# A change to a kernel

A Trainium2 kernel in Tile. Each change is traced through the code before it is run; then its result is given, and at the end why.

## The inputs

From the reference program:

~~~python
D_MODEL = 1024
BATCH = 1
SEQ = 512
DEPTH = 2
CONV_CH = D_MODEL // 2
CONV_GROUPS = 8
CONV_WIDTH = 31
MLA_HEADS = 8
QK_NOPE = 64
QK_ROPE = 32
V_HEAD = 64
Q_LORA = 384
KV_LORA = 256
ROPE_THETA = 10000.0
Q_BLOCK = 128
MIX_WIDTH = CONV_CH + MLA_HEADS * V_HEAD
IN_COLS = 2 * CONV_CH + Q_LORA + KV_LORA + QK_ROPE
POOL_WINDOWS = (2, 4, 8, 16)
POOL_GROUPS = len(POOL_WINDOWS)
POOL_GROUP = D_MODEL // POOL_GROUPS
D_FF = 2816
FFN_CONV = 3
EPS = 1e-6
N_EVEN = (DEPTH + 1) // 2
N_ODD = DEPTH // 2
kernel_name = "hybrid_conv_mla_pool_convffn"
_drawn_inputs = setup_inputs
def setup_inputs(seed: int = 0) -> dict:
    key = jax.random.key(seed)
    ks = iter(jax.random.split(key, 40))
    f32 = jnp.float32
    def nrm(shape, fan_in):
        return jax.random.normal(next(ks), shape, f32) * (fan_in ** -0.5)
    def gain(shape):
        return 1.0 + 0.02 * jax.random.normal(next(ks), shape, f32)
    def bias(shape):
        return 0.02 * jax.random.normal(next(ks), shape, f32)
    x = jax.random.normal(next(ks), (BATCH, SEQ, D_MODEL), f32)
    offsets = jax.random.randint(next(ks), (BATCH, 1), 0, 1024, dtype=jnp.int32)
    positions = offsets + jnp.arange(SEQ, dtype=jnp.int32)[None, :]
    E, O, L = N_EVEN, N_ODD, DEPTH
    return {
        "x": x,
        "positions": positions,
        "norm_mix_e": gain((E, D_MODEL)),
        "w_in": nrm((E, D_MODEL, IN_COLS), D_MODEL),
        "conv_w": nrm((E, CONV_WIDTH, CONV_CH), CONV_WIDTH),
        "conv_b": bias((E, CONV_CH)),
        "conv_ln_g": gain((E, CONV_CH)),
        "conv_ln_b": bias((E, CONV_CH)),
        "q_norm_g": gain((E, Q_LORA)),
        "w_uq": nrm((E, Q_LORA, MLA_HEADS * (QK_NOPE + QK_ROPE)), Q_LORA),
        "kv_norm_g": gain((E, KV_LORA)),
        "w_ukv": nrm((E, KV_LORA, MLA_HEADS * (QK_NOPE + V_HEAD)), KV_LORA),
        "w_out": nrm((E, MIX_WIDTH, D_MODEL), MIX_WIDTH),
        "norm_mix_o": gain((O, D_MODEL)),
        "pool_w": nrm((O, POOL_GROUPS, POOL_GROUP, POOL_GROUP), POOL_GROUP),
        "pool_scale": gain((O, D_MODEL)),
        "norm_ffn": gain((L, D_MODEL)),
        "w_up": nrm((L, D_MODEL, 2 * D_FF), D_MODEL),
        "ffn_conv_w": nrm((L, FFN_CONV, D_FF), FFN_CONV),
        "ffn_conv_b": bias((L, D_FF)),
        "w_down": nrm((L, D_FF, D_MODEL), D_FF),
        "final_norm": gain((D_MODEL,)),
    }
def setup_inputs(seed=0):
    import zlib
    import numpy as np
    out = dict(_drawn_inputs(seed))
    spreads = {}
    factors = {'norm_mix_e': 5.066,
     'conv_b': 15.982,
     'conv_ln_g': 71.815,
     'conv_ln_b': 81.901,
     'q_norm_g': 8.0,
     'kv_norm_g': 8.0,
     'norm_mix_o': 36.251,
     'pool_scale': 41.488,
     'norm_ffn': 13.082,
     'ffn_conv_b': 19.75,
     'final_norm': 20.335}
    for name, (base, spread) in spreads.items():
        noise = np.random.default_rng([zlib.crc32(name.encode()), seed]).standard_normal(out[name].shape)
        drawn = base * np.exp(spread * noise) if base else spread * noise
        out[name] = __import__('jax').numpy.asarray(drawn.astype(out[name].dtype))
    for name, factor in factors.items():
        out[name] = (out[name] * factor).astype(out[name].dtype)
    return out
~~~

## The kernel

This version passes the check below.

~~~python
import math
from contextlib import ExitStack
import concourse.bass as bass
import concourse.tile as tile
from concourse import mybir
from concourse._compat import with_exitstack
F32 = mybir.dt.float32
F32R = mybir.dt.float32r
I32 = mybir.dt.int32
AF = mybir.ActivationFunctionType
ALU = mybir.AluOpType
AX = mybir.AxisListType
P = 128
S = 512
DM = 1024
KD = DM // P
DFF = 2816
NF = DFF // P
HEADS = 8
CW = 31
EPS = 1e-6
SCALE = 1.0 / math.sqrt(96.0)
NEG = -3.0e36
WINDOWS = (2, 4, 8, 16)
BIG = 1.5 * 2.0**23
HUGE = 1.5 * 2.0**34
TURN_LIMIT = 0.4999999
RSQRT_MAGIC = float(0x5F3759DF)
C_NE, C_CB, C_LG, C_LB, C_QG, C_KG, C_NO, C_PS, C_NF, C_FN = 0, 8, 12, 16, 20, 23, 25, 33, 41, 57
C_CW = 65
C_FW = C_CW + CW * 4
C_FB = C_FW + 2 * 3 * NF
N_COL = C_FB + 2 * NF
WARM = 40
PE_TAPS = 16
W_PAD, T_PAD, R_PAD = 48, 80, 184
GLU, LAT, BLK, END = 3, 4, 2, 0
@with_exitstack
def kernel_body(
    ctx: ExitStack,
    tc: tile.TileContext,
    xT: bass.AP,
    pos: bass.AP,
    cols: bass.AP,
    w_in0: bass.AP,
    w_in1: bass.AP,
    w_uq: bass.AP,
    w_ukv: bass.AP,
    w_out: bass.AP,
    pool_w: bass.AP,
    w_up: bass.AP,
    w_down: bass.AP,
    turns: bass.AP,
    squares: bass.AP,
    mask: bass.AP,
    bands: bass.AP,
    out: bass.AP,
):
    nc = tc.nc
    act, dve, pool, pe = nc.scalar, nc.vector, nc.gpsimd, nc.tensor
    p_c = ctx.enter_context(tc.tile_pool(name="consts", bufs=1))
    p_x = ctx.enter_context(tc.tile_pool(name="resid", bufs=KD))
    p_w = ctx.enter_context(tc.tile_pool(name="weights", bufs=3))
    p_t = ctx.enter_context(tc.tile_pool(name="temps", bufs=8))
    p_s = ctx.enter_context(tc.tile_pool(name="small", bufs=16))
    p_d = ctx.enter_context(tc.tile_pool(name="bounce", bufs=1, space=bass.MemoryType.DRAM))
    p_ps = ctx.enter_context(tc.tile_pool(name="psum", bufs=6, space=bass.MemoryType.PSUM))
    count = [0]
    def uid(s):
        count[0] += 1
        return f"{s}{count[0]}"
    def bank():
        return p_ps.tile([P, S], F32, tag="ps", name=uid("ps"))
    def aux(tag="aux"):
        return p_ps.tile([P, S], F32, tag=tag, bufs=1, name=uid(tag))
    def temp():
        return p_t.tile([P, 2 + S], F32, tag="t", name=uid("t"))[:, :S]
    def small(n=4, dt=F32):
        return p_s.tile([P, 8], dt, tag=f"s{dt}", name=uid("s"))[:, :n]
    def split(dst, src):
        i = act.copy(dst[0], src)
        dve.tensor_tensor(dst[1], src, dst[0].bitcast(F32), op=ALU.subtract)
        return i
    def split_scaled(dst, src, scale):
        act.activation(dst[0], src, AF.Copy, scale=scale)
        dve.scalar_tensor_tensor(
            dst[1], src, scale, dst[0].bitcast(F32), op0=ALU.mult, op1=ALU.subtract
        )
    def mm3(ps, a, b, start, stop):
        pe.matmul(ps, a[0], b[0], start=start, stop=False)
        pe.matmul(ps, a[0], b[1], start=False, stop=False)
        pe.matmul(ps, a[1], b[0], start=False, stop=stop)
    def pair(t, lo=0, hi=S):
        if isinstance(t, tuple):
            return t[0][:, lo:hi], t[1][:, lo:hi]
        return t[:, 0, lo:hi], t[:, 1, lo:hi]
    def halves(pl, tag, n, bufs):
        hl = [[pl.tile([P, S], F32R, tag=tag + i, bufs=bufs, name=uid(tag + i)) for _ in range(n)]
              for i in "hl"]
        return list(zip(*hl))
    def part(w, i, n=P):
        return w[0][:, i * n : (i + 1) * n], w[1][:, i * n : (i + 1) * n]
    def rows_of(t, a, b):
        return t[a:b, 0, :], t[a:b, 1, :]
    stream = (
        [(w_in0[k], 512) for k in range(KD)]
        + [(w_in1[m], 1024) for m in (4, 5, 6, 7, 8, 9, 0, 1, 2, 3)]
        + [(w_uq[0], 768), (w_ukv[0], 1024), (w_ukv[1], 1024)]
        + [(w_uq[i], 768) for i in (1, 2, 3)]
        + [(w_out[i], 1024) for i in (0, 1, 2, 4, 5, 6, 3, 7)]
    )
    for l in range(2):
        if l:
            stream += [(pool_w[i], 1024) for i in range(2)]
        stream += [(w_up[2 * NF * l + i], 1024) for i in range(2 * NF)]
        stream += [(w_down[NF * l + i], 1024) for i in range(NF)]
    raws, ready = [], []
    p_w.tile([P, W_PAD], F32, tag="pad", bufs=1, name="w_pad")
    given = [0]
    def fetch():
        src, n = stream[len(raws)]
        raw = p_w.tile([P, 1024], F32, tag="raw", name=uid("raw"))[:, :n]
        nc.sync.dma_start(raw, src)
        raws.append(raw)
    def prepare():
        i = len(ready)
        if i == len(raws):
            fetch()
        n = stream[i][1]
        hi = p_w.tile([P, 1024], F32R, tag="hi", name=uid("hi"))[:, :n]
        lo = p_w.tile([P, 1024], F32R, tag="lo", name=uid("lo"))[:, :n]
        copied = split((hi, lo), raws[i])
        raws[i] = None
        ready.append((hi, lo))
        return copied
    def weights(ahead=1):
        given[0] += 1
        while len(ready) < min(given[0] + ahead, len(stream)):
            prepare()
        w = ready[given[0] - 1]
        ready[given[0] - 1] = None
        return w
    idle = p_c.tile([P, P], mybir.dt.bfloat16, name="idle")
    dve.memset(idle, 0.0)
    p_t.tile([P, T_PAD], F32, tag="pad", bufs=1, name="t_pad")
    misc = p_s.tile([P, 24], F32, tag="misc", bufs=1, name="misc")
    spare, floor, q_scale = misc[:, 0:1], misc[:, 4:8], misc[:, 8:12]
    mv = misc[:, 12:20].rearrange("p (a b) -> p a b", b=2)
    dve.memset(spare, 1.0)
    act.activation(spare, spare, AF.Copy)
    ps = bank()
    for _ in range(WARM):
        pe.matmul(ps[:, :P], idle, idle, start=True, stop=True)
    col = p_c.tile([P, N_COL], F32, name="col")
    nc.sync.dma_start(col[:, :C_CW], cols[:, :C_CW])
    def c(i):
        return col[:, i : i + 1]
    sq = p_c.tile([P, 3, P], F32, name="sq")
    ident, ones, fold_kr = sq[:, 0, :], sq[:, 1, :], sq[:, 2, :]
    causal = p_c.tile([P, S], F32, name="causal")
    held = []
    def behind(i):
        held[:] = [i]
    def rsqrt(v, n=4):
        t, y, w = small(n, I32), small(n), small(n)
        dve.tensor_scalar(t, v.bitcast(I32), 1, None, op0=ALU.logical_shift_right)
        dve.tensor_scalar(
            y.bitcast(I32), t, -1.0, RSQRT_MAGIC, op0=ALU.mult, op1=ALU.add
        )
        for _ in range(3):
            dve.tensor_tensor(w, y, y, op=ALU.mult)
            dve.scalar_tensor_tensor(w, w, -0.5, v, op0=ALU.mult, op1=ALU.mult)
            last = dve.scalar_tensor_tensor(y, w, 1.5, y, op0=ALU.add, op1=ALU.mult)
        behind(last)
        return y
    class Squares:
        def __init__(self, n, engine=None):
            self.n, self.parts, self.engine = n, [], engine or pool
        def add(self, src, last=False):
            t = p_t.tile([P, S], F32, tag="sqr", bufs=3, name=uid("sqr"))
            act.activation(t, src, AF.Square)
            if self.parts and not last:
                self.engine.tensor_tensor(self.parts[0], self.parts[0], t, op=ALU.add)
            else:
                self.parts.append(t)
    def rstd(stats, blocks=range(4), floor=None, keep=None):
        ps = aux()
        nb = len(blocks)
        v = small(nb * len(stats))
        for k, st in enumerate(stats):
            for i, b in enumerate(blocks):
                at = 2 * (nb * k + i)
                for n, t in enumerate(st.parts):
                    pe.matmul(
                        ps[:, at : at + 2], t[:, b * P : (b + 1) * P], ones[:, 0:2],
                        start=n == 0, stop=n == len(st.parts) - 1,
                    )
            cols_of = ps[:, 2 * nb * k : 2 * nb * (k + 1) : 2]
            vk = v[:, nb * k : nb * (k + 1)]
            if floor is None:
                dve.tensor_scalar(vk, cols_of, 1.0 / st.n, EPS, op0=ALU.mult, op1=ALU.add)
            else:
                dve.scalar_tensor_tensor(
                    vk, cols_of, 1.0 / st.n, floor, op0=ALU.mult, op1=ALU.add
                )
        if keep is not None:
            dve.tensor_scalar(keep, v, EPS, None, op0=ALU.mult)
        return rsqrt(v, nb * len(stats))
    def spread_bank(r, blocks=2, tag="aux"):
        ps = aux(tag)
        for i in range(blocks):
            d = p_t.tile([P, P], F32, tag="diag", bufs=3, name=uid("d"))
            dve.tensor_scalar(d, ident, r[:, i : i + 1], None, op0=ALU.mult)
            pe.matmul(ps[:, i * P : (i + 1) * P], ones, d, start=True, stop=True)
        return ps[:, : blocks * P]
    def spread(r, dst):
        act.copy(dst, spread_bank(r, 4))
    def rows_tile():
        return p_t.tile([P, S], F32, tag="rows", bufs=2, name=uid("rows"))
    p_pad = tc.alloc_tile_pool(name="pad", bufs=1, side="right")
    p_pad.tile([P, R_PAD], F32, name="pad")
    p_m = tc.alloc_tile_pool(name="mixer", bufs=1, side="left", reuse_waits="tile")
    p_xg = tc.alloc_tile_pool(name="xg0", bufs=KD, side="right", reuse_waits="tile")
    def xg_tiles(pl):
        return halves(pl, "xg", KD, KD)
    x = []
    xg = xg_tiles(p_xg)
    stat = Squares(DM)
    for k in range(KD):
        xk = p_x.tile([P, S], F32, tag="x", name=uid("x"))
        nc.sync.dma_start(xk, xT[k * P : (k + 1) * P, :])
        x.append(xk)
        fetch()
        if k < 3:
            opened = prepare()
        split_scaled(pair(xg[k]), xk, c(C_NE + k))
    nc.sync.dma_start(sq, squares)
    nc.sync.dma_start(col[:, C_CW:], cols[:, C_CW:])
    pos_i = p_t.tile([P, 64], I32, tag="rope_i", bufs=1, name="pos_i")
    nc.sync.dma_start(pos_i, pos)
    dig = p_t.tile([P, 6], F32, tag="rope_d", bufs=1, name="dig")
    nc.sync.dma_start(dig, turns)
    nc.sync.dma_start(causal, mask)
    ah = p_t.tile([P, 64], F32R, tag="rope_h", bufs=1, name="ah")
    rt = temp().rearrange("p (j t) -> p j t", t=64)
    pr, rd = (
        p_m.tile([P, 2, S], F32, tag="k", bufs=2, name=uid("rope"))
        .rearrange("p a b -> p (a b)")[:, :640].rearrange("p (j t) -> p j t", t=64)
        for _ in range(2)
    )
    ang, al, yt, yc, rr = (rt[:, i, :] for i in range(5))
    trig = rt[:, 5:8, :]
    ctab = [p_m.tile([P, S], F32, name=f"ctab{e}") for e in range(2)]
    ktab = p_m.tile([P, S], F32, tag="q", bufs=3, name="ktab")
    def fold(v, r, m):
        dve.tensor_scalar(r, v, m, -m, op0=ALU.add, op1=ALU.add)
        dve.tensor_tensor(v, v, r, op=ALU.subtract)
    def rotary():
        dve.tensor_copy(yt, pos_i)
        dve.tensor_scalar(ang, yt, dig[:, 0:1], None, op0=ALU.mult)
        dve.tensor_copy(ah, ang)
        dve.tensor_tensor(al, ang, ah.bitcast(F32), op=ALU.subtract)
        for j in range(5):
            d = dig[:, 1 + j : 2 + j]
            dve.tensor_scalar(pr[:, 2 * j, :], ah.bitcast(F32), d, None, op0=ALU.mult)
            dve.tensor_scalar(pr[:, 2 * j + 1, :], al, d, None, op0=ALU.mult)
        fold(pr, rd, HUGE)
        fold(pr, rd, BIG)
        dve.tensor_reduce(yt, pr.rearrange("p j t -> p t j"), axis=AX.X, op=ALU.add)
        fold(yt, rr, BIG)
        dve.tensor_scalar(yc, yt, 0.25, None, op0=ALU.add)
        fold(yc, rr, BIG)
        for v in (yt, yc):
            dve.tensor_scalar(v, v, -TURN_LIMIT, TURN_LIMIT, op0=ALU.max, op1=ALU.min)
        for i, (v, s) in enumerate(((yc, 1.0), (yt, -1.0), (yt, 1.0))):
            act.activation(trig[:, i, :], v, AF.Sin, scale=s * 2.0 * math.pi)
        bounce = p_d.tile([64, S], F32, name="rope_rows")
        for g, i in enumerate((0, 0, 1, 2)):
            nc.sync.dma_start(
                bounce[g * 16 : (g + 1) * 16, :].rearrange("f (b t) -> (f b) t", b=8),
                trig[:, i, :],
            )
        pool.memset(ctab[0][0:64, :], 1.0)
        pool.memset(ctab[1][64:128, :], 1.0)
        nc.sync.dma_start(ctab[0][64:128, :], bounce)
        nc.sync.dma_start(ctab[1][0:64, :], bounce)
        nc.sync.dma_start(ktab[0:64, :], bounce)
        nc.sync.dma_start(ktab[64:128, :], bounce)
    with tc.issue_after(opened.ins):
        for k in range(KD):
            stat.add(x[k])
    acc4 = [bank() for _ in range(4)]
    for k in range(KD):
        w = weights(2)
        for m in range(4):
            mm3(acc4[m], part(w, m), pair(xg[k]), k == 0, k == KD - 1)
        if k == 5:
            r0 = rstd([stat], keep=floor)
    rows0 = rows_tile()
    spread(r0, rows0)
    rotary()
    def project():
        w = weights()
        ps = bank()
        for k in range(KD):
            mm3(ps, part(w, k), pair(xg[k]), k == 0, k == KD - 1)
        return ps
    u, ys, work, pe_work = [], [], [], []
    def conv(m):
        cw = C_CW + CW * m
        side = p_m.tile([P, S], F32, tag="side", bufs=4, name=uid("side"))
        ys.append(side)
        st = {}
        def open_acc():
            st["acc"] = aux("conv")
            act.activation(
                st["acc"], u[m][:, CW - 1 : CW - 1 + S], AF.Identity,
                bias=c(C_CB + m), scale=c(cw + CW - 1),
            )
        def pe_tap(j):
            if j == 0:
                st["acc"] = aux()
            d = p_m.tile([P, P], F32, tag="tapped", bufs=4, name=uid("tap"))
            pool.tensor_scalar(d, ident, c(cw + j), None, op0=ALU.mult)
            pe.matmul(st["acc"], d, u[m][:, j : j + S], start=j == 0, stop=j == PE_TAPS - 1)
        def tap(j):
            while m == 3 and pe_work:
                pe_work.pop(0)()
            if not st:
                open_acc()
            i = dve.scalar_tensor_tensor(
                st["acc"], u[m][:, j : j + S], c(cw + j), st["acc"],
                op0=ALU.mult, op1=ALU.add,
            )
            if held:
                tc.add_manual_dep(
                    i.ins, held.pop().ins.name,
                    mybir.DependencyInfo(
                        mybir.DependencyClass.NoSync, mybir.DependencyReason.DATA
                    ),
                    reason="background",
                )
        def close():
            bias = c(C_CB + m) if m == 3 else 0.0
            act.activation(side, st["acc"], AF.Identity, bias=bias, scale=1.0)
        n_pe = PE_TAPS if m == 3 else 0
        pe_work.extend((lambda j=j: pe_tap(j)) for j in range(n_pe))
        work.extend((lambda j=j: tap(j)) for j in range(n_pe, CW if m == 3 else CW - 1))
        work.append(close)
    def pump(nd, np_=0):
        for _ in range(min(np_, len(pe_work))):
            pe_work.pop(0)()
        for _ in range(min(nd, len(work))):
            work.pop(0)()
    def glu(ps_a, ps_g):
        t = temp()
        dve.tensor_tensor(t, ps_g, rows0, op=ALU.mult)
        s = temp()
        act.activation(s, t, AF.Sigmoid)
        if len(u) == 3:
            act.activation(spare, s[:, 0:1], AF.Exp)
        dve.tensor_tensor(s, s, rows0, op=ALU.mult)
        ut = p_m.tile([P, 640], F32, tag="u", bufs=4, name=uid("u"))[:, : CW - 1 + S]
        pool.memset(ut[:, : CW - 1], 0.0)
        dve.tensor_tensor(ut[:, CW - 1 :], ps_a, s, op=ALU.mult)
        u.append(ut)
        conv(len(u) - 1)
    def s4():
        return p_m.tile([P, 2, S], F32R, tag="s4", bufs=8, name=uid("s4"))
    glu(acc4[0], acc4[1])
    glu(acc4[2], acc4[3])
    def latent(n, gain, width):
        parts, stat = [], Squares(width, dve)
        for m in range(n):
            ps = project()
            parts.append(s4())
            split_scaled(pair(parts[m]), ps, c(gain + m))
            stat.add(ps)
            pump(LAT)
        return parts, stat
    cq, stat_q = latent(3, C_QG, 384)
    ckv, stat_kv = latent(2, C_KG, 256)
    ps = project()
    dve.tensor_tensor(ktab, ktab, rows0, op=ALU.mult)
    kt = temp()
    dve.tensor_tensor(kt, ps, ktab, op=ALU.mult)
    r = rstd([stat_q, stat_kv], floor=floor)
    r_q, r_kv = r[:, 0:4], r[:, 4:8]
    dve.tensor_scalar(q_scale, r_q, SCALE, None, op0=ALU.mult)
    for _ in range(2):
        ps_a = project()
        pump(GLU)
        ps_g = project()
        glu(ps_a, ps_g)
        pump(GLU)
    p_xg.release()
    p_a = tc.alloc_tile_pool(name="attn", bufs=1, side="right", reuse_waits="tile")
    keys = [p_m.tile([P, 2, S], F32, tag="k", bufs=2, name=f"keys{i}") for i in range(2)]
    def keys_of(hp):
        ps = bank()
        for k in range(2):
            mm3(ps, part(wk, k * 4 + hp), pair(ckv[k]), k == 0, k == 1)
        if hp == 0:
            spread(r_kv, rows_kv)
        ks = keys[hp % 2]
        for e in range(2):
            a, b = e * 64, e * 64 + 64
            dve.tensor_tensor(ks[a:b, e, :], ps[a:b, :], rows_kv[a:b, :], op=ALU.mult)
    qs, probs, pts, sums, att = {}, {}, {}, {}, []
    wq = [None]
    def queries(h):
        e = h % 2
        if e == 0:
            wq[0] = weights()
        ps = bank()
        for k in range(3):
            mm3(ps, part(wq[0], e * 3 + k), pair(cq[k]), k == 0, k == 2)
        q = p_m.tile([P, S], F32, tag="q", bufs=3, name=uid("q"))
        dve.tensor_tensor(q, ps, ctab[e], op=ALU.mult)
        qs[h] = q
    def scores(h):
        q, key = qs.pop(h), keys[h // 2 % 2][:, h % 2, :]
        pb = p_a.tile([P, 1280], F32, tag="prob", bufs=3, name=uid("prob"))
        mx, nb, ls = small(), small(), small()
        blocks, at = [], 0
        for i in range(4):
            w = (i + 1) * P
            ps = bank()
            pe.matmul(ps[:, :w], q[:, i * P : (i + 1) * P], key[:, :w], start=True, stop=True)
            p = pb[:, at : at + w]
            at += w
            dve.tensor_tensor_reduce(
                out=p, in0=ps[:, :w], in1=causal[:, S - w :], scale=1.0,
                scalar=-3.0e38, op0=ALU.add, op1=ALU.max, accum_out=mx[:, i : i + 1],
            )
            blocks.append(p)
            if i % 2:
                two = slice(i - 1, i + 1)
                dve.scalar_tensor_tensor(
                    nb[:, two], mx[:, two], -1.0, q_scale[:, two], op0=ALU.mult, op1=ALU.mult
                )
                for n in (i - 1, i):
                    act.activation(
                        blocks[n], blocks[n], AF.Exp, bias=nb[:, n : n + 1],
                        scale=q_scale[:, n : n + 1], accum_out=ls[:, n : n + 1],
                    )
            pump(BLK, i % 2)
        dve.reciprocal(ls, ls)
        for i in range(4):
            act.activation(blocks[i], blocks[i], AF.Copy, scale=ls[:, i : i + 1])
        probs[h] = blocks
        sums[h] = ls[:, 3:4]
    def transposes(h):
        blocks = probs.pop(h)
        pt = p_a.tile([P, 1280], F32, tag="pt", bufs=2, name=uid("pt"))
        at, views = 0, []
        for js in ((0,), (1, 3), (2,)):
            ps = bank()
            n = 0
            for j in js:
                views.append((j, pt[:, at + n : at + n + S - j * P]))
                for i in range(j, 4):
                    pe.transpose(ps[:, n : n + P], blocks[i][:, j * P : (j + 1) * P], ident)
                    n += P
            act.copy(pt[:, at : at + n], ps[:, :n])
            at += n
        pts[h] = [v for _, v in sorted(views, key=lambda v: v[0])]
    def values(h):
        hp, e = h // 2, h % 2
        if e == 0:
            att.append(s4())
        ps = bank()
        for j, pt in enumerate(pts.pop(h)):
            pe.matmul(
                ps[:, j * P :], vals[j][:, hp * P : (hp + 1) * P], pt,
                start=j == 0, stop=j == 3,
            )
        a = e * 64
        split(rows_of(att[hp], a, a + 64), ps[a : a + 64, :])
    rows_kv = rows_tile()
    queries(0)
    queries(1)
    ps = bank()
    pe.matmul(ps, fold_kr, kt, start=True, stop=True)
    for ks in keys:
        act.copy(ks[64:128, 0, :], ps[64:128, :])
        act.copy(ks[0:64, 1, :], ps[0:64, :])
    wk = weights()
    keys_of(0)
    wv = weights()
    vals = []
    for j in range(4):
        ps = bank()
        for k in range(2):
            mm3(ps, pair(ckv[k], j * P, (j + 1) * P), part(wv, k, S), k == 0, k == 1)
        v = p_a.tile([P, S], F32, tag="v", bufs=4, name=uid("v"))
        act.activation(v, ps, AF.Copy, scale=r_kv[:, j : j + 1])
        vals.append(v)
    for h in range(HEADS):
        scores(h)
        if h % 2 == 0 and h + 2 < HEADS:
            keys_of(h // 2 + 1)
        if h >= 1:
            transposes(h - 1)
        if h + 2 < HEADS:
            queries(h + 2)
        if h >= 2:
            values(h - 2)
        pump(END)
    pump(200, 200)
    accs = []
    def half(mp, ts, ks, first, w):
        if first and ks[0] == 0:
            accs.extend((bank(), bank()))
        for k in ks:
            for m in range(2):
                mm3(
                    accs[2 * mp + m], part(w, k * 2 + m), pair(ts[k]),
                    first and k == 0, not first and k == 3,
                )
    last_sum = sums[HEADS - 1]
    values(HEADS - 2)
    w0 = weights()
    half(0, att, (0, 1, 2), True, w0)
    transposes(HEADS - 1)
    act.activation(spare, last_sum, AF.Silu)
    w1 = weights()
    half(1, att, (0, 1, 2), True, w1)
    yts = []
    for i in range(4):
        ps = aux(("aux", "conv")[i % 2])
        for m in range(4):
            pe.transpose(ps[:, m * P : (m + 1) * P], ys[m][:, i * P : (i + 1) * P], ident)
        st = p_s.tile([P, 6], F32, tag="bn", bufs=2, name=uid("bn"))
        dve.bn_stats(out=st, in_=ps)
        dve.bn_aggr(out=mv[:, i, :], in_=st)
        yn = temp()
        act.copy(yn, ps)
        yts.append(yn)
    values(HEADS - 1)
    half(0, att, (3,), True, w0)
    half(1, att, (3,), True, w1)
    v = small()
    dve.tensor_scalar(v, mv[:, :, 1], EPS, None, op0=ALU.add)
    r_ln = rsqrt(v)
    for i in range(4):
        dve.tensor_scalar(
            yts[i], yts[i], mv[:, i, 0:1], r_ln[:, i : i + 1],
            op0=ALU.subtract, op1=ALU.mult,
        )
    us = []
    w2 = weights()
    for m in range(4):
        if m % 2 == 0:
            half(2, att, (m, m + 1), True, w2)
        ps = aux(("aux", "conv")[m % 2])
        for i in range(4):
            pe.transpose(ps[:, i * P : (i + 1) * P], yts[i][:, m * P : (m + 1) * P], ident)
        t = temp()
        act.activation(t, ps, AF.Silu, bias=c(C_LB + m), scale=c(C_LG + m))
        um = s4()
        split(pair(um), t)
        us.append(um)
    p_a.release()
    p_xg = tc.alloc_tile_pool(name="xg1", bufs=KD, side="right", reuse_waits="tile")
    xg = xg_tiles(p_xg)
    stat = Squares(DM)
    def residual(ps, m, gain, scale=None, apart=False):
        if scale is None:
            dve.tensor_tensor(x[m], ps, x[m], op=ALU.add)
        else:
            dve.scalar_tensor_tensor(x[m], ps, scale, x[m], op0=ALU.mult, op1=ALU.add)
        apart = apart and m == KD - 1
        if apart:
            stat.add(x[m], last=True)
        if gain is not None:
            split_scaled(pair(xg[m]), x[m], c(gain + m))
        if not apart:
            stat.add(x[m])
    ws = [weights(0), weights(0), weights(0)]
    for k in range(4):
        for m in range(6):
            mm3(accs[m], part(ws[m // 2], k * 2 + m % 2), pair(us[k]), False, k == 3)
    for m in range(6):
        residual(accs[m], m, C_NF)
    half(3, att, range(4), True, weights())
    half(3, us, range(4), False, weights())
    for m in (6, 7):
        residual(accs[m], m, C_NF)
    p_m.release()
    p_g = tc.alloc_tile_pool(name="gate", bufs=NF, side="left", reuse_waits="tile")
    def gslots(n):
        return halves(p_g, "g", n, NF)
    def up(layer):
        rows = rows_tile()
        fw = C_FW + layer * 3 * NF
        gs, slots = [], gslots(NF)
        def gate(f, pu, pv):
            ut = p_t.tile([P, 2 + S], F32, tag="t", name=uid("t"))
            pool.memset(ut[:, 0:2], 0.0)
            dve.tensor_tensor(ut[:, 2 : 2 + S], pu, rows, op=ALU.mult)
            a = temp()
            act.activation(
                a, ut[:, 2 : 2 + S], AF.Identity,
                bias=c(C_FB + layer * NF + f), scale=c(fw + 2 * NF + f),
            )
            for j in range(2):
                dve.scalar_tensor_tensor(
                    a, ut[:, j : j + S], c(fw + j * NF + f), a, op0=ALU.mult, op1=ALU.add
                )
            act.activation(a, a, AF.Silu)
            b = temp()
            dve.tensor_tensor(b, pv, rows, op=ALU.mult)
            dve.tensor_tensor(b, a, b, op=ALU.mult)
            split(pair(slots[f]), b)
            gs.append(slots[f])
        wu, wv = weights(), weights()
        pu, pv = bank(), bank()
        for k in range(KD):
            mm3(pu, part(wu, k), pair(xg[k]), k == 0, k == KD - 1)
            mm3(pv, part(wv, k), pair(xg[k]), k == 0, k == KD - 1)
        held = [(pu, pv)]
        for f in range(1, NF):
            pu = project()
            if f == 2:
                spread(r, rows)
            pv = project()
            held.append((pu, pv))
            if f == 1:
                r = rstd([stat])
            else:
                while held:
                    gate(len(gs), *held.pop(0))
        return gs
    def down(gs, gain):
        nonlocal stat
        stat = Squares(DM)
        ws = {}
        for m in range(KD):
            if m == KD - 1 and gain is None:
                return last_down(gs, ws)
            ps = bank()
            for f in range(NF):
                n = m * NF + f
                if n % 8 == 0:
                    ws[n // 8] = weights()
                mm3(ps, part(ws[n // 8], n % 8), pair(gs[f]), f == 0, f == NF - 1)
            residual(ps, m, gain, apart=True)
            if gain is None:
                act.activation(x[m], x[m], AF.Copy, scale=c(C_FN + m))
    def last_down(gs, ws):
        m, H = KD - 1, S // 2
        done = p_t.tile([P, S], F32, tag="sqr", bufs=3, name=uid("sqr"))
        stat.parts.append(done)
        def finish(h, rows):
            a, b = h * H, (h + 1) * H
            copy = temp()[:, :H]
            act.copy(copy, rows)
            os = [t for pair_ in gslots(2) for t in pair_]
            for lo, eng, queue in (
                (0, dve, nc.sync), (6, pool, nc.scalar), (2, dve, nc.sync), (4, dve, nc.sync)
            ):
                o = os.pop(0).bitcast(F32).rearrange("p (m t) -> p m t", t=H)
                r = rows if eng is dve else copy
                for k in range(2):
                    eng.tensor_tensor(o[:, k, :], x[lo + k][:, a:b], r, op=ALU.mult)
                queue.dma_start(
                    out[lo * P : (lo + 2) * P, a:b].rearrange("(m p) t -> p m t", p=P), o
                )
        def last_rstd():
            v, y, w = small(2), small(2), small(2)
            for i in range(2):
                ps = (rest[i])[:, 0:2]
                pe.matmul(ps, done[:, (2 + i) * P : (3 + i) * P], ones[:, 0:2], start=False, stop=True)
                dve.tensor_scalar(
                    v[:, i : i + 1], ps[:, 0:1], 1.0 / DM, EPS, op0=ALU.mult, op1=ALU.add
                )
            act.activation(y, v, AF.Sqrt)
            dve.reciprocal(y, y)
            dve.tensor_tensor(w, y, y, op=ALU.mult)
            dve.scalar_tensor_tensor(w, w, -0.5, v, op0=ALU.mult, op1=ALU.mult)
            dve.scalar_tensor_tensor(y, w, 1.5, y, op0=ALU.add, op1=ALU.mult)
            return y
        for h in range(2):
            a, b = h * H, (h + 1) * H
            ps = bank()
            for f in range(NF):
                n = m * NF + f
                if n // 8 not in ws:
                    ws[n // 8] = weights()
                g = pair(gs[f], a, b)
                mm3(ps[:, :H], part(ws[n // 8], n % 8), g, f == 0, f == NF - 1)
                if h and f == 2:
                    r = rstd([stat], (0, 1))
                if h and f == 9:
                    finish(0, spread_bank(r))
                if h and f == 12:
                    rest = [aux(t) for t in ("aux", "conv")]
                    for i in range(2):
                        pe.matmul(
                            rest[i][:, 0:2], stat.parts[0][:, (2 + i) * P : (3 + i) * P],
                            ones[:, 0:2], start=True, stop=False,
                        )
            xm = x[m][:, a:b]
            dve.tensor_tensor(xm, ps[:, :H], xm, op=ALU.add)
            dve.tensor_tensor(done[:, a:b], xm, xm, op=ALU.mult)
            act.activation(xm, xm, AF.Copy, scale=c(C_FN + m))
            if h == 0:
                act.activation(spare, xm[:, 0:1], AF.Sqrt, scale=0.0)
        finish(1, spread_bank(last_rstd()))
    gs = up(0)
    down(gs, C_NO)
    firsts, mids = gslots(2), gslots(2)
    raw = p_w.tile([P, 1024], F32, tag="raw", name="band_raw")
    nc.sync.dma_start(raw, bands[:, 0:1024])
    for i in range(2):
        split(firsts[i], raw[:, i * S : (i + 1) * S])
    for i in range(2):
        raw = p_w.tile([P, 1024], F32, tag="raw", name=uid("band_raw"))[:, :768]
        nc.sync.dma_start(raw, bands[:, 1024 + 768 * i : 1792 + 768 * i])
        for n in range(2):
            act.copy(mids[i][n][:, :384], raw[:, n * 384 : (n + 1) * 384])
    zs, zps, zslots = [], [], gslots(8)
    for h in range(2):
        w = weights()
        for i in range(4):
            ps = aux("conv") if (h, i) == (0, 3) else bank()
            for g in range(2):
                for k in range(2):
                    mm3(
                        ps[:, g * 256 : (g + 1) * 256],
                        pair(xg[4 * h + 2 * g + k], i * P, (i + 1) * P),
                        part(w, 2 * g + k, 256), k == 0, k == 1,
                    )
            zps.append((i, ps))
            if (h, i) == (0, 2):
                r = rstd([stat])
            if (h, i) >= (0, 2):
                while zps:
                    i, ps = zps.pop(0)
                    z = zslots[len(zs)]
                    split_scaled(pair(z), ps, r[:, i : i + 1])
                    zs.append(z)
    stat = Squares(DM)
    p_xg.release()
    p_xg = tc.alloc_tile_pool(name="xg2", bufs=KD, side="right", reuse_waits="tile")
    xg = xg_tiles(p_xg)
    for m in range(KD):
        g, h = m // 2, m // 4
        ps = bank()
        for i in (0, 2, 1, 3):
            z = pair(zs[4 * h + i], (m % 4) * P, (m % 4 + 1) * P)
            q0 = min(i * P, 256)
            o = ps[:, q0 : q0 + 256]
            if i == 0:
                b, b_lo = part(firsts[g // 2], g % 2, 256)
            else:
                b0 = 0 if i == 3 else P
                b = mids[g // 2][g % 2][:, b0 : b0 + 256]
            pe.matmul(o, z[0], b, start=i == 0, stop=False)
            pe.matmul(o, z[1], b, start=False, stop=i == 3)
            if i == 0:
                pe.matmul(o, z[0], b_lo, start=False, stop=False)
        residual(ps, m, C_NF + KD, c(C_PS + m))
    gs = up(1)
    down(gs, None)
    p_xg.release()
    p_pad.release()
    p_g.release()
def layout(inputs):
    import numpy as np
    a = {k: np.asarray(v) for k, v in inputs.items()}
    f32 = np.float32
    def tiles(w, n=1024):
        return np.ascontiguousarray(w.reshape(-1, P, n))
    def by_col(w):
        K, M = w.shape
        return w.reshape(K // P, P, M // P, P).transpose(2, 1, 0, 3)
    o = {}
    o["xT"] = np.ascontiguousarray(a["x"][0].T)
    o["pos"] = np.ascontiguousarray(np.tile(a["positions"].reshape(8, 64), (16, 1)))
    cols = [
        v.reshape(-1, P)
        for v in (
            a["norm_mix_e"], a["conv_b"], a["conv_ln_g"], a["conv_ln_b"], a["q_norm_g"],
            a["kv_norm_g"], a["norm_mix_o"], a["pool_scale"], a["norm_ffn"], a["final_norm"],
            a["conv_w"][0].T.reshape(4, P, CW).transpose(0, 2, 1), a["ffn_conv_w"],
            a["ffn_conv_b"],
        )
    ]
    o["cols"] = np.ascontiguousarray(np.concatenate(cols, 0).T)
    w = a["w_in"][0]
    ag = [w[:, i * P : (i + 1) * P] for i in range(8)]
    o["w_in0"] = tiles(np.concatenate([ag[0], ag[4], ag[1], ag[5]], 1), 512)
    kr = w[:, 1664:1696]
    kr = np.concatenate([kr, kr[:, 16:], kr[:, :16]], 1)
    cq, ckv = w[:, 1024:1408], w[:, 1408:1664]
    rest = np.concatenate([ag[2], ag[6], ag[3], ag[7], cq, ckv, kr, kr], 1)
    o["w_in1"] = tiles(by_col(rest))
    w = a["w_uq"][0].reshape(384, HEADS, 96)
    nope, rope = w[:, :, :64], w[:, :, 64:]
    rope = np.concatenate([rope, rope[:, :, 16:], rope[:, :, :16]], 2)
    w = np.concatenate([nope, rope], 2)
    w[:, 1::2] = np.concatenate([rope, nope], 2)[:, 1::2]
    w = w.reshape(3, P, 4, 2, P).transpose(2, 1, 3, 0, 4)
    o["w_uq"] = tiles(w, 768)
    w = a["w_ukv"][0].reshape(2, P, HEADS, 2, 64).transpose(3, 1, 0, 2, 4)
    o["w_ukv"] = tiles(w)
    w = a["w_out"][0].reshape(2, 4, P, 4, 256).transpose(0, 3, 2, 1, 4)[::-1]
    o["w_out"] = tiles(w)
    w = a["pool_w"][0].reshape(2, 2, 2, P, 256).transpose(0, 3, 1, 2, 4)
    o["pool_w"] = tiles(w)
    ups, downs = [], []
    for l in range(2):
        t = by_col(a["w_up"][l]).reshape(2, NF, P, 1024)
        ups.append(t.transpose(1, 0, 2, 3).reshape(2 * NF, P, 1024))
        t = a["w_down"][l].reshape(NF, P, KD, P).transpose(2, 0, 1, 3)
        t = t.reshape(NF, 8, P, P).transpose(0, 2, 1, 3)
        downs.append(t.reshape(NF, P, 1024))
    o["w_up"] = np.ascontiguousarray(np.concatenate(ups, 0))
    o["w_down"] = np.ascontiguousarray(np.concatenate(downs, 0))
    turns = np.zeros((P, 6), f32)
    freq = 1.0 / (f32(10000.0) ** (np.arange(0, 32, 2, dtype=f32) / f32(32)))
    turns[:, 0] = np.repeat(freq.astype(f32), 8)
    turns[:, 1:] = [float.fromhex(h) for h in (
        "0x1.45ep-3", "0x1.306p-15", "0x1.b9p-28", "0x1.c88p-39", "0x1.529fc2p-54")]
    o["turns"] = turns
    sq = np.zeros((P, 3, P), f32)
    sq[:, 0] = np.eye(P)
    sq[:, 1] = 1.0
    i = np.arange(P)
    sq[:, 2] = (i[:, None] < 64) & (i[:, None] % 32 == i[None, :] % 32)
    o["squares"] = sq
    m = np.zeros((P, S), f32)
    m[:, S - P :] = np.where(i[:, None] >= i[None, :], 0.0, NEG)
    o["mask"] = m
    b = np.zeros((P, 2560), f32)
    for g, w in enumerate(WINDOWS):
        t = np.arange(256)
        inside = (t[None, :] >= i[:, None]) & (t[None, :] < i[:, None] + w)
        eye = t[None, :] == i[:, None]
        b[:, g * 256 : (g + 1) * 256] = inside / np.minimum(t + 1, w)[None, :] - eye
        s = 1024 + g * 384 + P
        b[:, s : s + 256] = inside / w - eye
    o["bands"] = b
    return o
_OUTS = [((DM, S), "float32")]
def kernel(**inputs):
    import numpy as np
    import concourse.bacc as bacc
    from concourse.bass_utils import run_bass_kernel_spmd
    nc = bacc.Bacc("TRN2", target_bir_lowering=False, num_devices=1)
    arrays, args = {}, []
    for name, a in layout(inputs).items():
        arrays[f"in_{name}_dram"] = a
        args.append(
            nc.dram_tensor(
                f"in_{name}_dram", a.shape, mybir.dt.from_np(a.dtype), kind="ExternalInput"
            ).ap()
        )
    for i, (shape, dtype) in enumerate(_OUTS):
        dt = mybir.dt.from_np(np.dtype(dtype))
        args.append(nc.dram_tensor(f"out_{i}_dram", shape, dt, kind="ExternalOutput").ap())
    with tile.TileContext(nc) as tc:
        kernel_body(tc, *args)
    r = run_bass_kernel_spmd(nc, [arrays], core_ids=[0])
    return np.ascontiguousarray(r.results[0]["out_0_dram"].T)[None]
~~~

## The check

Each version is built for the chip and then run in the instruction-level simulator with its race detector on. The run must end, and the outputs must be finite and agree with the reference within bounds. A version can fail by a data race, a semaphore race, a deadlock, NaN or inf, wrong values, a read of memory that it has not written, or a refusal by the build. The simulator fills memory that was never written with NaN and refuses most reads of bytes that still belong to an earlier tile. Tile gives a tile its slot at its first write; tiles of one tag take their slots in the order in which the code first writes them, while other ready work may be reordered; a deadlock over slots is found when the kernel is built. The race detector takes semaphore waits and drains, with what follows from them, as order. Queue order serves between TensorE's matmuls and transposes, except in the row-tile case below; on another engine it does not order a compute instruction's write after an earlier compute instruction's read, whatever the distance. It also counts as data races, when nothing orders them, two engines on one PSUM bank and 32-partition quadrant, reads included; two matmuls from different row tiles of one tiling mode into one bank and quadrant; and two Pool instructions in which different Q7 cores both read or both write the same 16 partitions, the cores being counted from each operand's start partition. A wait on an engine's compute instruction covers its earlier compute instructions. Most reads of SBUF or PSUM bytes last written under another tensor's name are refused, padding included.

## Change 1, to the kernel above

~~~diff
--- before.py
+++ after.py
@@ -33,7 +33,8 @@
 N_COL = C_FB + 2 * NF
 WARM = 40
 PE_TAPS = 16
-W_PAD, T_PAD, R_PAD = 48, 80, 184
+OFFSETS = (16, 48, 32)
+W_PAD, T_PAD, R_PAD = 80, 16, 120
 GLU, LAT, BLK, END = 3, 4, 2, 0
 @with_exitstack
 def kernel_body(
@@ -127,8 +128,12 @@
         if i == len(raws):
             fetch()
         n = stream[i][1]
-        hi = p_w.tile([P, 1024], F32R, tag="hi", name=uid("hi"))[:, :n]
-        lo = p_w.tile([P, 1024], F32R, tag="lo", name=uid("lo"))[:, :n]
+        hi, lo = (
+            p_w.tile([P, 1024], F32R, tag=f"{t}{i % 3}", bufs=1, name=uid(t))[:, :n]
+            for t in ("hi", "lo")
+        )
+        if i < 3:
+            p_w.tile([P, OFFSETS[i]], F32, tag=f"pad{i}", bufs=1, name=f"w_pad{i}")
         copied = split((hi, lo), raws[i])
         raws[i] = None
         ready.append((hi, lo))
@@ -298,7 +303,6 @@
             r0 = rstd([stat], keep=floor)
     rows0 = rows_tile()
     spread(r0, rows0)
-    rotary()
     def project():
         w = weights()
         ps = bank()
@@ -379,6 +383,7 @@
             pump(LAT)
         return parts, stat
     cq, stat_q = latent(3, C_QG, 384)
+    rotary()
     ckv, stat_kv = latent(2, C_KG, 256)
     ps = project()
     dve.tensor_tensor(ktab, ktab, rows0, op=ALU.mult)
~~~

### Trace

1. Hunks.
- Constants: `OFFSETS = (16, 48, 32)` is new; pads go from 48, 80, 184 to 80, 16, 120 floats.
- `prepare`: tags "hi"/"lo" (bufs 3 of `p_w`) become `hi0..hi2`, `lo0..lo2` with bufs=1, chosen by `i % 3`; three never-written tiles `pad0..pad2` are added.
- `rotary()` is removed from after `spread(r0, rows0)`.
- `rotary()` is inserted between `latent(3, ...)` and `latent(2, ...)`. It touches `rt` (tag "t", bufs 8), `pr`/`rd` (tag "k", bufs 2), `ktab` (tag "q", bufs 3), `ctab`, `bounce`, `ah`.

2. Space. `hi`/`lo` remain 6 slots of 4096 B. Pads before: 192 + 320 + 736 = 1248 B per partition. After: 320 + 64 + 480 = 864 B, plus 64 + 192 + 128 = 384 B, total 1248 B. The grand total is equal. Left side gains 128 + 384 − 256 = 256 B, the right-side `p_pad` loses 256 B. All sizes are multiples of 32 B, so fp32 alignment holds.

3. Weight slots: can fixed rotation deadlock where a free pool did not? Weight i now needs weight i−3 released.
- Load loop: `if k < 3` prepares 0, 1, 2 into slots 0, 1, 2.
- `weights(2)` at k=0: given 1, ready to 3, nothing new. At k=1: prepares 3 into slot 0; weight 0's four `mm3` were traced at k=0. At k=7: given 8, prepares 9 into slot 0; weight 6 was consumed at k=6.
- `weights()` with ahead 1: given g prepares index g (0-based), needing g−3 released.

4. The tight stretch is w_out. Indices: w_in0 0–7, w_in1 8–17, w_uq/w_ukv 18–23, w_out 24–31.
- `w0` = 24 prepares 25 (needs 22, read by `queries(4)`,`(5)`, traced). `w1` = 25 prepares 26 (needs 23, read by `queries(6)`,`(7)`).
- `w2` = 26 prepares 27, needing 24; `half(0, att, (3,), True, w0)` stands earlier.
- `weights(0)` three times: 27 ready; 28 needs 25, last read in `half(1, att, (3,), True, w1)`; 29 needs 26, read by `half(2, ...)` in the `us` loop.
- `half(3, ..., weights())`: given 31 prepares 30 and 31, needing 27, 28, read in the `ws` loop above.
Each release depends only on earlier lines.

5. The long-lived weight `wk`. `queries(0)` takes 18 and prepares 19; `wk` = 19 prepares 20; `wv` = 20 prepares 21 (needs 18, done). `queries(2)` at h=0 takes 21 and prepares 22, which sits on slot 22 % 3 = 1, the slot of 19 = `wk`.

6. When is `wk` last read? `keys_of(h // 2 + 1)` at h=0, 2, 4. So `keys_of(3)` at h=4 reads it last. With a free pool, at h=0 the live weights are 19 and 21, and 20 (`wv`) was released after the `vals` loop, so 22 takes 20's slot. At h=2, 23 takes 21's slot. With `i % 3` and bufs=1, `hi1`/`lo1` of 22 must wait for the release of 19.

7. Who reads 22? `queries(4)`, traced at h=2, and `queries(5)` at h=3. So `queries(4)` needs split of 22, which needs `keys_of(3)` finished.

8. What does `keys_of(3)` need? Its reads of `wk` are only the `mm3` into `ps = bank()`, with `ckv`; the writes into `keys[1]` are DVE and do not read `wk`. As data, those matmuls depend on nothing late. But `ps` is of tag "ps", and tiles of one tag are first written in code order. The bank of `queries(4)` (h=2) is written in code before the bank of `keys_of(3)` (h=4). Cycle: first matmul of `queries(4)` waits for `hi1` of 22; `hi1` waits for release of 19; release waits for the `keys_of(3)` matmuls; their bank's first write waits behind the `queries(4)` bank. Even aside from order, `keys_of(2)` and `keys_of(3)` banks would each stay held until their DVE evacuation. The order rule closes the loop, so no schedule escapes it.

9. Moved `rotary()`. Tag "t": `rt` is created early but first written now, after glu's four temps; 8 slots suffice. `pr`/`rd` still precede `keys` on tag "k"; `ktab` is filled before `dve.tensor_tensor(ktab, ktab, rows0, ...)`, and `ctab` before `queries(0)`. `pos_i`, `dig` are loaded earlier. No unwritten read arises here.

10. Weighing. Space and the rotary move are clean. The slot cycle on `hi1`/`lo1` between weight 19 (`wk`) and weight 22 is structural and is met when the kernel is built, before any simulation. The forecast is a deadlock over slots.

Verdict before the run: it deadlocks (chance of passing: 5 in 100).

### Result

The version deadlocked.

~~~text
DeadlockException: Deadlock detected!
Tile hi195_1064 (needed by I-1066, InstTensorCopy from kernel.py::82) is waiting for a slot of tag 'hi1' of pool 'weights' (bufs=1); all of that tag's slots are held by hi155_906.
Tile raw358_1793 (needed by I-1794, InstDMACopy from kernel.py::124) is waiting for a slot of tag 'raw' of pool 'weights' (bufs=3); all of that tag's slots are held by raw194_1062, raw327_1644, raw336_1688.
Tile hi337_1690 (needed by I-1692, InstTensorCopy from kernel.py::82) is waiting for a slot of tag 'hi2' of pool 'weights' (bufs=1); all of that tag's slots are held by hi231_1219.
If the tiles on a line above must be live at the same time, raise bufs= for their tag or give some of them another tag.
  line 869, in kernel: with tile.TileContext(nc) as tc:
~~~

## Trying a fix

Steps 6 to 8 found it: `hi195_1064` is weight 22, refused tag 'hi1' by `hi155_906`, which is `wk`, weight 19. A repair must give weight 22 the slot of weight 20 and weight 24 that of `wk`, keeping the fixed tags; `lo` follows likewise.

~~~diff
--- before.py
+++ after.py
@@ -130,5 +130,5 @@
         n = stream[i][1]
         hi, lo = (
-            p_w.tile([P, 1024], F32R, tag=f"{t}{i % 3}", bufs=1, name=uid(t))[:, :n]
+            p_w.tile([P, 1024], F32R, tag=f"{t}{(i + (i > 21)) % 3}", bufs=1, name=uid(t))[:, :n]
             for t in ("hi", "lo")
         )
~~~

Weight 22 follows 20, whose reads end with `vals`; 23 follows 21; 24 follows 19, and `keys_of(3)` stands before the `queries(6)` that prepares 24. From 25 on the rotation again needs only weight i-3, already traced, and the last three weights stay apart in `last_down`. Space is unchanged. The remaining risk is a race or a stale read that the build stop hid, from the moved `rotary()` or the shifted pads; it looks small. Chance of passing: 86 in 100.

The patched version passed the check.

The run confirms the cause and the rest of the change, the later `rotary()` and the new pads included; the patched version was not run on a chip. The patch cures the fault and gives up only the plain `i % 3` mapping. "must give weight 22 the slot of weight 20 and weight 24 that of `wk`" is too strong: weight 24 could also take the slot of 22, last read in `queries(5)`.

## Why change 1 failed

The deciding rule comes from the check: tiles of one tag are first written in code order, and this holds for the "ps" banks of `queries(4)` and `keys_of(3)` too. Before the change, one tag with three slots protected these lines: weight 22 took the slot of weight 20 (`wv`, released after the `vals` loop) while weights 19 and 21 stayed live.

On a chip. The build stops while the instructions are being ordered, so no program exists and nothing reaches a chip.

The trace in hindsight. Steps 5 to 8 decided it, and they hold. Step 9's clearance of the moved `rotary()` is borne out: the patched version keeps that move, `OFFSETS` and the pads 80, 16, 120, and passes. The patched version has tiles of the same tags and sizes and is built without a space refusal, in line with step 2.

To carry over. When a shared tag with bufs=N is replaced by `i % N` tags with bufs=1, list for every i the last read of tile i−N, and check that it comes in code before the first read of tile i. A long-lived tile such as `wk` fails this where a free pool would have reused another slot. A last read that comes later is a deadlock where it also waits on the readers of tile i, as here through the order of the "ps" banks.
